# A change to a kernel

A Trainium2 kernel in Tile. Each change is traced through the code before it is run; then its result is given, and at the end why.

## The inputs

From the reference program:

~~~python
D_MODEL = 1024
BATCH = 1
SEQ = 256
DEPTH = 1
N_MEM = 256
EPS = 1e-6
GLA_HEADS = 4
GLA_DK = D_MODEL // 16
GLA_DV = D_MODEL // 8
GLA_RANK = 16
GLA_GATE_NORMALIZER = 16.0
GLA_CHUNK = 64
MOBA_HEADS = 4
MOBA_DH = D_MODEL // 16
MOBA_BLOCK = 256
MOBA_TOPK = 3
MOBA_QBLOCK = 128
MEM_HEADS = 4
MEM_DH = D_MODEL // 16
GLA_QK_W = GLA_HEADS * GLA_DK
GLA_V_W = GLA_HEADS * GLA_DV
MOBA_W = MOBA_HEADS * MOBA_DH
MEM_W = MEM_HEADS * MEM_DH
D_MIX = GLA_V_W + MOBA_W + MEM_W
IN_SPLITS = (GLA_QK_W, GLA_QK_W, GLA_V_W, GLA_V_W, GLA_RANK, MOBA_W, MOBA_W, MOBA_W, MEM_W)
D_IN = sum(IN_SPLITS)
N_GROUPS = 4
EXPERTS_PER_GROUP = 8
N_EXPERTS = N_GROUPS * EXPERTS_PER_GROUP
MOE_TOPK = 2
MOE_FF = D_MODEL // 2
MOE_BLOCK = 128
DEPTH_2 = 2
N_MIXERS = 2
N_ATTN_LAYERS = (DEPTH_2 + 1) // 2
N_SSM_LAYERS = DEPTH_2 // 2
HEAD_DIM = 64
N_HEADS = D_MODEL // (2 * HEAD_DIM)
Q_BLOCK = 128
REL_BUCKETS = 32
REL_MAX_DIST = 128
GROUP_CH = 16
GROUPS = D_MODEL // GROUP_CH
SSM_STATE = 64
def setup_inputs(seed=0):
    out = dict(first_inputs(seed))
    for name, value in second_inputs(seed + 1).items():
        if name != "x":
            out[name + "_2"] = value
    return out
def setup_inputs(seed=0):
    import zlib
    import numpy as np
    out = dict(_drawn_inputs(seed))
    spreads = {}
    factors = {'mem_norm_g': 8.0,
     'gla_out_norm_g': 22.44,
     'moba_q_norm_g': 31.181,
     'moba_k_norm_g': 27.407,
     'mem_q_norm_g': 8.0,
     'mem_k_norm_g': 8.0,
     'b_router_group': 51.615,
     'b_router_expert': 24.718,
     'ssm_lam_re_2': 200.0,
     'ssm_c_re_2': 123.528,
     'ssm_c_im_2': 124.536,
     'ssm_b_glu_2': 64.0,
     'b_gla_gk': 3.259,
     'ffn_norm_g': 7.601,
     'attn_subln_g_2': 43.768,
     'ssm_lam_im_2': 33.328,
     'ssm_log_dt_2': 37.248,
     'ssm_b_re_2': 45.736,
     'ssm_b_im_2': 45.584,
     'norm_g_2': 8.0,
     'attn_lam_2': 8.0,
     'rel_bias_2': 5.897,
     'ple_w_gate_2': 3.753}
    for name, (base, spread) in spreads.items():
        noise = np.random.default_rng([zlib.crc32(name.encode()), seed]).standard_normal(out[name].shape)
        drawn = base * np.exp(spread * noise) if base else spread * noise
        out[name] = jnp.asarray(drawn.astype(out[name].dtype))
    for name, factor in factors.items():
        out[name] = (out[name] * factor).astype(out[name].dtype)
    return out
~~~

## The kernel

This version passes the check below. Parts that the changes do not touch are left out, as marked.

~~~python
import math
from contextlib import nullcontext
import numpy as np
import concourse.bass as bass
from concourse import mybir
F32 = mybir.dt.float32
F32R = mybir.dt.float32r
BF = mybir.dt.bfloat16
I32 = mybir.dt.int32
AF = mybir.ActivationFunctionType
OP = mybir.AluOpType
AX = mybir.AxisListType
P = 128
# ... lines 14 to 36 left out
    same = (q // 64) == (k // 64)
# ... lines 38 to 53 left out
    off, at, parts = {}, 0, []
# ... lines 55 to 61 left out
    off, at, parts = {}, 0, []
# ... lines 63 to 127 left out
    at = []
# ... lines 129 to 175 left out
class Build:
# ... lines 177 to 181 left out
        V = self.nc.vector
# ... lines 183 to 199 left out
        V.scalar_tensor_tensor(t, t, RS_B, t, op0=OP.add, op1=OP.mult)
        V.scalar_tensor_tensor(w, t, RS_C, w, op0=OP.add, op1=OP.mult)
# ... lines 202 to 206 left out
        V.scalar_tensor_tensor(w, t, 1.5, w, op0=OP.add, op1=OP.mult)
        return w
    def squares(self, halves):
        ss = self.sm.tile([P, 2], F32, name="ss2", tag="ss2", bufs=4)
        for h in range(2):
            self.last = self.nc.scalar.activation(self.junk[:, 0:512], halves[h], AF.Square, accum_out=ss[:, h:h + 1])
# ... lines 213 to 234 left out
    def mm3(self, ps, act, ak, w, wk, c0, c1, first, last, pin=lambda i: i):
# ... lines 236 to 240 left out
        pin(nc.tensor.matmul(ps, lo[:, ak, :], whi[:, c0:c1], start=False, stop=last))
# ... lines 242 to 271 left out
    def bcast_row(self, pool, src_row, n, tag, bufs=None, eng=None):
# ... lines 273 to 275 left out
    def pool(self, name, bufs=1, side="left"):
# ... lines 277 to 281 left out
    def run(self):
        nc, tc, a = self.nc, self.tc, self.a
        from contextlib import ExitStack
        with ExitStack() as es:
# ... lines 286 to 296 left out
            with self.pool("prm") as prm:
# ... lines 298 to 307 left out
                with self.pool("mo") as mo:
                    self.mo = mo
# ... lines 310 to 328 left out
    def block1(self):
# ... lines 330 to 374 left out
        nc.scalar.add_instruction(mybir.InstLoadActFuncSet(act_func_set_id=6, name=nc.get_next_instruction_name(), ins=[], outs=[]))
# ... lines 376 to 403 left out
        def evac(pss, scale, tag, bufs, fn=AF.Copy):
# ... lines 405 to 412 left out
        def block(b):
# ... lines 414 to 417 left out
            with self.tc.issue_after(self.his[-3].ins if b < 4 else self.exp.ins):
# ... lines 419 to 478 left out
    def block1_out(self):
# ... lines 480 to 485 left out
        def part(t, hh, w, k, first, last):
            self.mm3(pss[t][hh], act[t], k, w, k % 2, hh * 512, hh * 512 + 512, first, last)
# ... lines 488 to 563 left out
        nc, b1, sm, V = self.nc, self.b1, self.sm, self.nc.vector
# ... lines 565 to 658 left out
        nc, b1, sm, V = self.nc, self.b1, self.sm, self.nc.vector
# ... lines 660 to 687 left out
        nc, b1, sm, V = self.nc, self.b1, self.sm, self.nc.vector
# ... lines 689 to 710 left out
            on = b1.tile([P, 512], F32, name="on", tag="tmp", bufs=3)
# ... lines 712 to 720 left out
    def moe(self):
        nc, mo = self.nc, self.mo
        tc, L, rs, V = self.tc, self.L, self.rs, self.nc.vector
        self.rp["d"] = mo
        self.prefetch(0, RINGS)
        def T(n, shape, dt=F32):
            return mo.tile([P] + shape, dt, name=n)
# ... lines 728 to 765 left out
        def one_hot(gr, ts=(0, 1), o=None):
            o = o or mo.tile([P, 2, 4, CAP], F32, name="OH", tag="OH", bufs=1)
# ... lines 768 to 772 left out
        zero = mo.tile([32, 256], BF, name="zero", tag="slk", bufs=2)
# ... lines 774 to 776 left out
        wz = mo.tile([P, 1024], BF, name="wz", tag="yhi", bufs=2)
# ... lines 778 to 797 left out
        slots, g = T("slots", [2, 32]), T("g", [2, 2])
        def slot_values():
# ... lines 800 to 807 left out
            ss = mo.tile([P, 4, P], F32, name="sl", tag="yhi", bufs=2)
            gs = mo.tile([P, 4, 2, 32], F32, name="gr", tag="yhi", bufs=2)
# ... lines 810 to 821 left out
        xg = mo.tile([P, 8, CAP], F32, name="xg1", tag="ylo", bufs=2)
        for h in range(2):
            gained(xg[:, 4 * h:4 * h + 4, :], pg1[:, 128 * h:128 * h + 128], 4 * h, CAP)
        def gather_steps(oh_of, n, x):
            xg = mo.tile([P, 8, n], F32, name="xg", tag="ylo" if n == CAP else "xg",
                         bufs=2 if n == CAP else 1)
            for half in range(2):
# ... lines 829 to 832 left out
                xt = mo.tile([P, 512], F32, name="xt", tag="yhi", bufs=2)
# ... lines 834 to 843 left out
        def gather(oh_of, n, x):
            xg = mo.tile([P, 8, n], F32, name="xg", tag="ylo" if n == CAP else "xg",
                         bufs=2 if n == CAP else 1)
            xt = []
            for half in range(2):
# ... lines 849 to 852 left out
                xt.append(mo.tile([P, 512], F32, name="xt", tag="yhi", bufs=2))
# ... lines 854 to 863 left out
        def expert(units, xg, s0, ohT, cols, acc, mid=None):
# ... lines 865 to 874 left out
            sg = mo.tile([P, P], F32, name="sg", tag="slk", bufs=2)
# ... lines 876 to 878 left out
            if mid:
                next(mid)
            pt = self.tpt("hidT")
            nc.tensor.transpose(pt[:, 0:P], hid, self.ident)
            hT = mo.tile([P, P], F32, name="hidT", tag="slk", bufs=2)
            V.tensor_copy(hT, pt[:, 0:P])
            oT = ohT()
            ys = []
            for hh in range(2):
                pd = self.mmt("pd")
                u = units(4 + hh).rearrange("p (k c) -> p k c", k=4)
                for j in range(4):
                    nc.tensor.matmul(pd[32 * j:32 * j + 32, :], hT[:, 32 * j:32 * j + 32], u[:, j, :],
                                     start=True, stop=True, skip_group_check=True)
                yhi = mo.tile([P, 512], F32R, name="yhi", tag="yhi", bufs=2)
                ylo = mo.tile([P, 512], F32R, name="ylo", tag="ylo", bufs=2)
                self.hilo(yhi, ylo, pd, gcol)
                ys.append((yhi, ylo))
            def add(hh):
                for t in range(2):
                    o, first, last = acc(t, hh)
                    nc.tensor.matmul(o, oT[:, t * P:(t + 1) * P], ys[hh][0], start=first, stop=False)
                    nc.tensor.matmul(o, oT[:, t * P:(t + 1) * P], ys[hh][1], start=False, stop=last)
                    if first and last:
                        xs = self.x[t][:, hh * 512:(hh + 1) * 512]
                        V.tensor_tensor(xs, xs, o, OP.add)
            if mid:
                next(mid)
            add(0)
            if mid:
                for _ in mid:
                    pass
                self.late = lambda: add(1)
            else:
                add(1)
            return ys[1][1]
        def main_ohT(e):
            po = self.tpt("ohT")
            for t in range(2):
                nc.tensor.matmul(po[:, t * P:(t + 1) * P], posb[:, t, e:e + 1].to_broadcast([P, P]), self.identb,
                                 start=True, stop=True)
            oT = mo.tile([P, 256], F32R, name="oT", tag="oT", bufs=1)
            V.tensor_scalar(oT, po[:, 0:256], self.C("slotp"), None, op0=OP.is_equal)
            return oT
        posb = T("posb", [2, 32], BF)
        V.tensor_copy(posb, pos)
        cmax = T("cmax", [1])
        V.tensor_reduce(cmax, pr[:, 64:96], AX.X, OP.max)
        cnt = T("cnt", [32])
        V.tensor_copy(cnt, pr[:, 64:96])
        cnti = T("cnti", [1], I32)
        V.tensor_copy(cnti, cmax)
        macc = [[self.acc(f"macc{t}{h}") for h in range(2)] for t in range(2)]
        self.late = None
        check = 27
        for e in range(NE):
            if e == NE - 1:
                for p in self.rstack[::-1]:
                    p.__exit__(None, None, None)
                self.hlB = self.pool("hlB", HL, "right")
                self.hl = self.hlB.__enter__()
            s0 = CAP * (e % 4)
            if e < check or e > check + 2:
                self.prefetch(6 * e, RINGS, None, 6 * check + 13 if e < check else 6 * NE)
            def cols():
                if e == 0:
                    slot_values()
                return slots[:, 1, e:e + 1], slots[:, 0, e:e + 1]
            def mid():
                for xg_ in gather_steps(lambda t: OH[:, t].rearrange("p e s -> p (e s)"), P, self.x):
                    xgs.append(xg_)
                    yield
            xgs = []
            y = expert(lambda i: self.units[6 * e + i], xg, s0,
                       lambda: main_ohT(e), cols, lambda t, h, e=e: (macc[t][h], e == 0, e == NE - 1),
                       mid() if e == 0 else None)
            if e == 0:
                xg = xgs[-1]
            elif e % 4 == 3 and e < NE - 1:
                OH = one_hot(e // 4 + 1)
# ... lines 959 to 968 stand in the diff
                with tc.issue_after(nc.sync.dma_start(done, y[0:1, 0:16].bitcast(F32)).ins):
                    self.prefetch(6 * e + 6, RINGS)
        for hh in range(2):
            for t in range(2):
                xs = self.x[t][:, hh * 512:(hh + 1) * 512]
                V.tensor_tensor(xs, xs, macc[t][hh], OP.add)
    def overflow(self, cnt, cmax, pos, oh, g, gather, expert):
        nc, tc, a, mo, V = self.nc, self.tc, self.a, self.mo, self.nc.vector
        nr = 256 // CAP
        flag = mo.tile([P, nr, NE], I32, name="flag", tag="OH", bufs=1)
        for r in range(nr):
            V.tensor_scalar(flag[:, r, :], cnt, float(CAP * r) + 0.5, None, op0=OP.is_gt)
        nrt = mo.tile([P, 1], F32, name="nrt")
        nri = mo.tile([P, 1], I32, name="nri")
        V.memset(nrt, 0.0)
        for r in range(nr):
            V.scalar_tensor_tensor(nrt, cmax, float(CAP * r) + 0.5, nrt, op0=OP.is_gt, op1=OP.add)
        V.tensor_copy(nri, nrt)
        Ga = mo.tile([P, 2, NE + 1], F32, name="Ga")
        for t in range(2):
            V.tensor_scalar(Ga[:, t, 0:NE], oh[0][:, t, :], g[:, 0, t:t + 1], None, op0=OP.mult)
            V.scalar_tensor_tensor(Ga[:, t, 0:NE], oh[1][:, t, :], g[:, 1, t:t + 1], Ga[:, t, 0:NE],
                                   op0=OP.mult, op1=OP.add)
            V.tensor_copy(Ga[:, t, NE:NE + 1], self.rs[t])
        xs = self.dr.tile([P, 2048], F32, name="xsave")
        for t in range(2):
            nc.sync.dma_start(xs[:, t * D:(t + 1) * D], self.x[t])
        ec = mo.tile([P, 1], F32, name="ec")
        rc = mo.tile([P, 1], F32, name="rc")
        V.memset(rc, 0.0)
        flat = flag.rearrange("p r e -> p (r e)")
        rounds = nc.values_load(nri[0:1, 0:1], min_val=0, max_val=nr)
        with tc.For_i(1, rounds, 1) as r:
            V.tensor_scalar(rc, rc, float(CAP), None, op0=OP.add)
            V.memset(ec, -1.0)
            with tc.For_i(0, NE, 1) as e:
                V.tensor_scalar(ec, ec, 1.0, None, op0=OP.add)
                fl = nc.values_load(flat[0:1, bass.ds(r * NE + e, 1)], min_val=0, max_val=1)
                with tc.If(fl > 0):
                    sel = mo.tile([P, NE], F32, name="osel")
                    V.tensor_scalar(sel, self.C("w32"), ec, float(-NE), op0=OP.add, op1=OP.add)
                    V.tensor_scalar(sel, sel, 0.0, None, op0=OP.is_equal)
                    ohr, q = [], mo.tile([P, NE], F32, name="oq")
                    pgs = self.mmt("opgs")
                    po = self.tpt("ooh")
                    for t in range(2):
                        pe = mo.tile([P, 1], F32, name=f"ope{t}")
                        V.tensor_tensor(q, sel, pos[:, t, :], OP.mult)
                        V.tensor_reduce(pe, q, AX.X, OP.add)
                        V.tensor_scalar(pe, pe, rc, -1.0, op0=OP.subtract, op1=OP.add)
                        of = mo.tile([P, P], F32, name="ohf", tag="slk", bufs=2)
                        V.tensor_scalar(of, self.C("slot4"), pe, None, op0=OP.is_equal)
                        nc.tensor.matmul(pgs[:, 0:NE + 1], of, Ga[:, t, :], start=t == 0, stop=t == 1)
                        nc.tensor.transpose(po[:, t * P:(t + 1) * P], of, self.ident)
                        ohr.append(of)
                    gcol = mo.tile([P, 1], F32, name="ogc")
                    rcol = mo.tile([P, 1], F32, name="orc")
                    V.tensor_tensor(q, sel, pgs[:, 0:NE], OP.mult)
                    V.tensor_reduce(gcol, q, AX.X, OP.add)
                    V.tensor_copy(rcol, pgs[:, NE:NE + 1])
                    oT = mo.tile([P, 256], F32R, name="ooT", tag="oT", bufs=1)
                    V.tensor_copy(oT, po[:, 0:256])
                    xo = self.load(xs)
                    xg = gather(lambda t: ohr[t][:, 0:CAP], CAP, [xo[:, t * D:(t + 1) * D] for t in range(2)])
                    units = [self.load(a["moe"][bass.ds(e, 1), i].rearrange("o p c -> (o p) c")) for i in range(6)]
                    expert(units.__getitem__, xg, 0, lambda: oT, lambda: (rcol, gcol),
                           lambda t, hh: ((self.mmt if t else self.tpt)("oacc"), True, True))
    att_v, att_qk = (0, 6), (2, 4, 8, 10)
    def block2(self):
        nc, tc, wk = self.nc, self.tc, self.wk
        o2 = self.off["p2"]
        n2 = max(e for _, e in o2.values())
        prm = wk.tile([P, n2], F32, name="prm2")
        nc.gpsimd.dma_start(prm, self.a["p2"])
        def p2(n):
            s, e = o2[n]
            return prm[:, s:e]
        self.p2 = p2
        with self.pool("s5p") as self.sp:
            self.ffn(0, 0, 0, self.s5_prep())
# ... lines 1049 to 1072 left out
    def add_normed(self, t, halves, grow, half=0, last=False):
        nc, tc = self.nc, self.tc
        with self.tc.issue_after(self.last.ins) if t == 1 else nullcontext():
# ... lines 1076 to 1082 left out
        for h in range(2):
            with tc.issue_after(r_) if h and not last else nullcontext():
                w = gained(1) if h else w0
            xs = self.x[t][:, h * 512:h * 512 + 512]
            r_ = nc.vector.scalar_tensor_tensor(xs, w, r, xs, op0=OP.mult, op1=OP.add).ins
            if last:
                nc.sync.dma_start(self.out[t * P:(t + 1) * P, h * 512:h * 512 + 512], xs)
        if not last:
# ... lines 1091 to 1097 left out
    def ffn(self, f, l, n0, hook=None):
        nc, wk, a = self.nc, self.wk, self.a
        if f == 0:
            act, rs = [], []
            for t in range(2):
                act.append(self.to_T(self.x[t], self.gains(l, n0)))
                with self.tc.issue_after(self.hi.ins):
# ... lines 1105 to 1149 left out
        with self.tc.issue_after(self.act.ins):
# ... lines 1151 to 1174 left out
        V = nc.vector
# ... lines 1176 to 1302 left out
    def ple_proj(self, l, tiles, ps, pin=lambda i: i):
# ... lines 1304 to 1343 left out
        V = self.nc.vector
# ... lines 1345 to 1348 left out
        V.tensor_scalar(n, r, 1.4426950408889634, 12582912.0, op0=OP.mult, op1=OP.add)
# ... lines 1350 to 1353 left out
        V.tensor_scalar(q, r, co[8], co[7], op0=OP.mult, op1=OP.add)
# ... lines 1355 to 1358 left out
        V.tensor_scalar(r.bitcast(I32), n, 8388608.0, None, op0=OP.mult)
# ... lines 1360 to 1362 left out
        V = nc.vector
# ... lines 1364 to 1398 left out
        def cmul(dr, di, xr, xi, yr, yi, u, w, V=V):
# ... lines 1400 to 1431 left out
        V.tensor_scalar(WI, WI, sgn, None, op0=OP.mult)
# ... lines 1433 to 1476 left out
        V = nc.vector
# ... lines 1478 to 1545 left out
    def s5(self):
        nc, tc, a, wk = self.nc, self.tc, self.a, self.wk
        V = nc.vector
        with tc.tile_pool(name="ssm", bufs=1) as sp:
# ... lines 1550 to 1639 left out
            def out(q, lhs, m, last):
                for k in range(4):
                    for j in range(4):
                        i = 4 * k + j
                        pin(nc.tensor.matmul(po[q][32 * j:32 * j + 32, k * P:(k + 1) * P], lhs(k, j),
                                             m[k // 2][:, i % 8 * P:(i % 8 + 1) * P], start=False, stop=last,
# ... lines 1646 to 1743 left out
            def some(ks, passes, first=False, last=False):
                for t in range(2):
                    todo = [(k, p) for k in ks for p in passes]
                    for k, (x, y) in todo:
                        pin(nc.tensor.matmul(ps0[t], act[t][x][:, k, :], w0[k][y], start=first and (k, (x, y)) == todo[0],
                                             stop=last and (k, (x, y)) == todo[-1]))
# ... lines 1750 to 1754 left out
            some((1, 3, 5, 7), with_hi + with_lo, last=True)
# ... lines 1756 to 1807 left out
~~~

## The check

Each version is built for the chip and then run in the instruction-level simulator with its race detector on. The run must end, and the outputs must be finite and agree with the reference within bounds. A version can fail by a data race, a semaphore race, a deadlock, NaN or inf, wrong values, a read of memory that it has not written, or a refusal by the build. The simulator fills memory that was never written with NaN and refuses most reads of bytes that still belong to an earlier tile. Tile gives a tile its slot at its first write; tiles of one tag take their slots in the order in which the code first writes them, while other ready work may be reordered; a deadlock over slots is found when the kernel is built.

## Change 1, to the kernel above

~~~diff
--- before.py
+++ after.py
@@ -959,10 +959,12 @@
                 xg = gather(lambda t: OH[:, t].rearrange("p e s -> p (e s)"), P, self.x)
             if e == check:
                 rv = nc.values_load(cnti[0:1, 0:1], min_val=0, max_val=256)
+                mark, last = (mo.tile([P, 1], F32, name=n) for n in ("mark", "last"))
+                V.tensor_copy(last, y[:, 0:1].bitcast(F32))
                 with tc.If(rv > CAP):
                     self.overflow(cnt, cmax, pos, oh, g, gather, expert)
-                mark = mo.tile([P, 1], F32, name="mark")
-                with tc.issue_after(nc.gpsimd.tensor_copy(mark, y[:, 0:1].bitcast(F32)).ins):
+                    nc.gpsimd.memset(mark, 0.0)
+                with tc.issue_after(nc.gpsimd.tensor_copy(mark, last).ins):
                     self.prefetch(6 * e + 6, RINGS, nc.gpsimd, 6 * check + 22)
             if e == check + 2:
                 done = self.dr.tile([1, 16], F32, name="done")
~~~

### Trace

1. The diff, in order.
 - Two tiles, `mark` and `last`, each `[P, 1]` F32 from `mo`, are created before the `tc.If`. `mark` was created after it.
 - `V.tensor_copy(last, y[:, 0:1].bitcast(F32))` is added before the `tc.If`. It reads column 0 of `y` and writes `last`.
 - `nc.gpsimd.memset(mark, 0.0)` is added as the last statement inside the `If`.
 - The copy after the `If` now reads `last` instead of `y`. It still heads the `issue_after` block of the prefetch.
 - No PSUM bank, hand-written semaphore or shape of existing data is touched.

2. Names. Does the new local `last` capture another one? In `add`, `o, first, last = acc(t, hh)` binds its own local. The printed part of `expert` reads `last` only there. The generator's `n` is scoped to the generator. Both tiles carry explicit names, as `T` does with `name=n`, where many helper tiles of different names live together. So `mark` and `last` do not fight over one slot.

3. Operands of the added vector copy. `y` is `ys[1][1]`, the F32R `ylo` tile `[P, 512]` of expert 27, filled by `self.hilo(yhi, ylo, pd, gcol)` before `expert` returns. The slice is 128 partitions by one 4-byte element, viewed as F32, and the output is 4 bytes per partition in SBUF. All 128 elements of `last` are written. The GpSimd operands are SBUF too, so its lack of a PSUM port does not matter. Growth is one small padded tile.

4. `ylo` slots. The tag has `bufs=2`. At e = 27, `y` holds one slot. Inside `overflow`, `gather(..., CAP, ...)` takes a `ylo` slot for `xg`, then `expert` takes two more. Before the change `y` had a reader written after the `If`, so its release depended on that reader. Now its last readers are the `add(1)` matmuls and the vector copy, all written before the `If`. Can the earlier release let an overflow tile overwrite `y` while it is read? The release depends on all accessors, the vector copy among them, so the new writer waits for it. Slot pressure falls.

5. Is `last` itself safe across the `If`? It has one write, `V.tensor_copy(last, ...)`, and one read, the GpSimd copy after the `If`. It is a cross-engine dependency from vector to GpSimd, which Tile's tracking covers. No overflow tile printed has that name.

6. `mark` when `rv > CAP` is false. The memset is skipped; does anything then read unwritten bytes? The only printed access after the `If` is `nc.gpsimd.tensor_copy(mark, last)`, which writes all of `mark` and reads `last`, written unconditionally. Nothing printed reads `mark`. No NaN can come from it.

7. `mark` when the branch is taken. The memset and the copy are both GpSimd writes to the same 128 x 4 bytes. The Trainium skill states that consecutive Pool instructions are no barrier between Q7 cores, but core k serves partitions 16k to 16k+15 in both, so each core rewrites its own partitions. Tile also records the write-after-write pair. The memset's neighbours inside the `If` are the loops of `overflow`, which do not touch `mark`.

8. Slot of `mark`. Its first write is inside the `If`, so the slot is given there, while its last access lies outside. Could this be a circular wait? The tag has one tile, created once at `e == check`, so no earlier holder must be released. The memset waits for nothing after the `If`, and the copy waits for the `If`; the direction is forward only. How the builder carries a tile first written in a conditional out of it is not printed.

9. Prefetch. `self.prefetch(6 * e + 6, RINGS, nc.gpsimd, 6 * check + 22)` is called with 168 and bound 184, as before. Its GpSimd instructions queue behind the copy, which now has a data dependency on the `If` through `mark`. The loads inside `overflow` come earlier in code and need none of these units. Does holding the prefetch later starve expert 28? Nothing in the `If` waits on expert 28. The body of `prefetch` is left out. At e = 29 the `done` DMA reads that iteration's `y` and is untouched; e = 0 to 26 and 31 do not enter the hunk.

10. Weighing. No fault follows from the printed lines. The riskiest access is `mark`, first written in a branch that may be skipped; it closes with the unconditional `tensor_copy(mark, last)`, whose source is written before the `If`. The remaining doubt is the builder's treatment of that slot. The forecast is a pass.

Verdict before the run: it passes the check (chance of passing: 73 in 100).

### Result

The version passed the check. It also gave the right result on a Trainium2 chip.

## Why change 1 passed

A near version deadlocked:

~~~text
DeadlockException: Deadlock detected!
Tile xg_4315 (needed by I-4193, BassTileConditionalBlock from kernel.py::963) is waiting for a slot of tag 'ylo' of pool 'mo' (bufs=2); only 1 of that tag's slots is held (by ylo_4141), but this control-flow block can't start until as many are free as its body uses.
If the tiles on a line above must be live at the same time, raise bufs= for their tag or give some of them another tag.
  line 1805, in kernel: with _tile.TileContext(nc) as tc:
~~~

From that version to this one:

~~~diff
--- before.py
+++ after.py
@@ -960,9 +960,10 @@
             if e == check:
                 rv = nc.values_load(cnti[0:1, 0:1], min_val=0, max_val=256)
-                mark = mo.tile([P, 1], F32, name="mark")
+                mark, last = (mo.tile([P, 1], F32, name=n) for n in ("mark", "last"))
+                V.tensor_copy(last, y[:, 0:1].bitcast(F32))
                 with tc.If(rv > CAP):
                     self.overflow(cnt, cmax, pos, oh, g, gather, expert)
                     nc.gpsimd.memset(mark, 0.0)
-                with tc.issue_after(nc.gpsimd.tensor_copy(mark, y[:, 0:1].bitcast(F32)).ins):
+                with tc.issue_after(nc.gpsimd.tensor_copy(mark, last).ins):
                     self.prefetch(6 * e + 6, RINGS, nc.gpsimd, 6 * check + 22)
             if e == check + 2:
~~~

The risk lies in the `ylo` tag, which has two slots. `y` is expert 27's `ylo` tile. The body of the `If` uses `ylo` for the gathered `xg` and for both halves inside `expert`. The message states the rule: the block cannot start until as many slots are free as its body uses.

`nc.gpsimd.memset(mark, 0.0)` inside the `If` and the later `tensor_copy(mark, ...)` write the same tile, so the copy must follow the block. In the near version that copy read `y`. `y` therefore stayed live until after the `If`, while the `If` waited for its slot. The message fits: `xg_4315` waits and one slot is held by `ylo_4141`, likely this `y`.

Here `V.tensor_copy(last, y[:, 0:1].bitcast(F32))` is written before the `If` and is `y`'s last printed reader. The copy after the block reads `last`, which is no `ylo` tile, so both slots can come free first.

The earlier kernel also read `y` after the `If`. It had no `memset` of `mark` in the body, so nothing printed tied that copy to the block, and it could likely be scheduled ahead of it.

The trace in hindsight. The forecast was right, but the decisive cycle was never stated. Step 4 came closest: it saw that `y`'s last reader now precedes the `If` and that the body takes `ylo` slots. Step 9 noted that the copy waits for the `If` through `mark`. Joining the two would have shown why reading `last` instead of `y` is essential.

Step 10, "The riskiest access is `mark`", is false: the riskiest point is `y`'s `ylo` slot, closed by the copy into `last`.

Steps 2 and 8 rested partly on a guess about naming and about a tile first written in a conditional; the pass settles both for this build. Step 9 left `prefetch` unseen. As arguments of the call, its 168 and 184 recount correctly.

To carry over. When a tile is written inside a Tile `If` and again after it, list what the later instruction reads: if it reads a tile that was written before the block, is not used in its body, and has a tag that the body needs in full, the block cannot start. Check that such a value is copied out before the block.
